# A change to a kernel

A Trainium2 kernel in raw Bass. Each change is traced through the code before it is run; then its result is given, and at the end why.

## The inputs

From the reference program:

~~~python
D_MODEL = 2048
BATCH = 1
SEQ = 512
DEPTH = 1
DEC_BATCH = 8
DEC_SEQ = 8
PAST_LEN = 4096
PAGE_SIZE = 128
HEAD_DIM = 128
N_Q_HEADS = 8
N_KV_HEADS = 2
ATTN_W = N_Q_HEADS * HEAD_DIM
KV_W = N_KV_HEADS * HEAD_DIM
LRU_W = D_MODEL // 2
N_LRU_BLOCKS = 8
LRU_BLOCK = LRU_W // N_LRU_BLOCKS
CONV_W = 4
LRU_C = 8.0
MIX_W = ATTN_W + LRU_W
IN_W = ATTN_W + 2 * KV_W + 2 * LRU_W
D_FF = 4 * D_MODEL
WINDOW = 128
ATTN_BLOCK = WINDOW
N_BUCKETS = 32
MAX_DISTANCE = 128
N_META = 16
EPS = 1e-6
kernel_name = "hymba_griffin_swa_sink_hybrid_step"
_drawn_inputs = setup_inputs
def setup_inputs(seed: int = 0) -> dict:
    key = jax.random.key(seed)
    ks = jax.random.split(key, 32)
    f32 = jnp.float32
    def nrm(k, shape, scale):
        return jax.random.normal(k, shape, f32) * scale
    kv_buf = min(WINDOW, PAST_LEN)
    u = jax.random.uniform(ks[15], (DEPTH, LRU_W), f32, 0.9, 0.999)
    a0 = u ** (1.0 / LRU_C)
    lru_lambda = jnp.log(a0) - jnp.log1p(-a0)
    return {
        "x_prompt": nrm(ks[0], (BATCH, SEQ, D_MODEL), 1.0),
        "x_sample": nrm(ks[1], (DEC_BATCH, DEC_SEQ, D_MODEL), 1.0),
        "cache_k_win": nrm(ks[2], (DEPTH, DEC_BATCH, kv_buf, N_KV_HEADS, HEAD_DIM), 1.0),
        "cache_v_win": nrm(ks[3], (DEPTH, DEC_BATCH, kv_buf, N_KV_HEADS, HEAD_DIM), 1.0),
        "state_conv": nrm(ks[4], (DEPTH, DEC_BATCH, CONV_W - 1, LRU_W), 1.0),
        "state_lru": nrm(ks[5], (DEPTH, DEC_BATCH, LRU_W), 0.5),
        "meta_tokens": nrm(ks[6], (N_META, D_MODEL), 1.0),
        "norm_mix_g": 1.0 + nrm(ks[7], (DEPTH, D_MODEL), 0.02),
        "w_in": nrm(ks[8], (DEPTH, D_MODEL, IN_W), D_MODEL ** -0.5),
        "conv_w": nrm(ks[9], (DEPTH, CONV_W, LRU_W), CONV_W ** -0.5),
        "conv_b": nrm(ks[10], (DEPTH, LRU_W), 0.01),
        "w_gate_a": nrm(ks[11], (DEPTH, N_LRU_BLOCKS, LRU_BLOCK, LRU_BLOCK), LRU_BLOCK ** -0.5),
        "b_gate_a": nrm(ks[12], (DEPTH, LRU_W), 0.01),
        "w_gate_x": nrm(ks[13], (DEPTH, N_LRU_BLOCKS, LRU_BLOCK, LRU_BLOCK), LRU_BLOCK ** -0.5),
        "b_gate_x": nrm(ks[14], (DEPTH, LRU_W), 0.01),
        "lru_lambda": lru_lambda,
        "attn_sinks": nrm(ks[16], (DEPTH, N_Q_HEADS), 1.0),
        "rel_bias": nrm(ks[17], (N_BUCKETS, N_Q_HEADS), 0.5),
        "attn_out_g": 1.0 + nrm(ks[18], (DEPTH, ATTN_W), 0.02),
        "rec_out_g": 1.0 + nrm(ks[19], (DEPTH, LRU_W), 0.02),
        "w_out": nrm(ks[20], (DEPTH, MIX_W, D_MODEL), MIX_W ** -0.5),
        "norm_mlp_g": 1.0 + nrm(ks[21], (DEPTH, D_MODEL), 0.02),
        "w_up": nrm(ks[22], (DEPTH, D_MODEL, D_FF), D_MODEL ** -0.5),
        "w_down": nrm(ks[23], (DEPTH, D_FF, D_MODEL), D_FF ** -0.5),
        "final_norm_g": 1.0 + nrm(ks[24], (D_MODEL,), 0.02),
    }
def setup_inputs(seed=0):
    import zlib
    import numpy as np
    out = dict(_drawn_inputs(seed))
    spreads = {}
    factors = {'b_gate_a': 24.069,
     'b_gate_x': 8.0,
     'attn_sinks': 8.0,
     'attn_out_g': 72.186,
     'rec_out_g': 68.452,
     'norm_mlp_g': 13.315,
     'final_norm_g': 22.616}
    for name, (base, spread) in spreads.items():
        noise = np.random.default_rng([zlib.crc32(name.encode()), seed]).standard_normal(out[name].shape)
        drawn = base * np.exp(spread * noise) if base else spread * noise
        out[name] = __import__('jax').numpy.asarray(drawn.astype(out[name].dtype))
    for name, factor in factors.items():
        out[name] = (out[name] * factor).astype(out[name].dtype)
    return out
~~~

## The kernel

This version passes the check below. Parts that the changes do not touch are left out, as marked.

~~~python
from contextlib import ExitStack
import numpy as np
import concourse.bass as bass
from concourse import mybir
F32 = mybir.dt.float32
F32R = mybir.dt.float32r
ALU = mybir.AluOpType
ACT = mybir.ActivationFunctionType
AX = mybir.AxisListType
P = 128
D_MODEL = 2048
SEQ = 512
META = 16
DEC_B = 8
DEC_T = 8
HEADS = 8
KV = 2
GQ = HEADS // KV
WINDOW = 128
LRU_W = 1024
NB = LRU_W // P
# ... lines 22 to 24 left out
BUCKETS = 32
EPS = 1e-6
TP = META + SEQ
TS = DEC_B * DEC_T
T = TP + TS
HALF = T // 2
TA = T - META
HA = TA // 2
KT = D_MODEL // P
BANK = 512
SEQ_S = HIST + DEC_T
CONV_IN = HIST + TP + DEC_B * SEQ_S
LT = CONV_IN - HIST
LH = LT // 2
S0 = TP + HIST
SLAB_K = 8
SLAB = SLAB_K * P
RING = 4
RAW = 2
SLABS_REC = 2 * NB * 2
SLABS_QKV = (HEADS + 2 * KV) * 2
SLABS_IN = SLABS_REC + SLABS_QKV
SLABS_OUT = KT * 2
FC = 8
CHUNKS = D_FF // P // FC
SLABS_CHUNK = FC * 2 + KT
S_OUT = SLABS_IN
S_MLP = SLABS_IN + SLABS_OUT
SLABS = S_MLP + CHUNKS * SLABS_CHUNK
# ... lines 54 to 59 stand in the diff
GELU_C = float(np.sqrt(2.0 / np.pi))
GELU_K = 0.044715 ** 0.5
_COLS = [("g_mix", KT), ("conv_w", CONV_W * NB), ("conv_b", NB), ("b_a", NB), ("b_x", NB), ("lam", NB),
         ("g_att", HEADS), ("g_rec", NB), ("g_mlp", KT), ("g_fin", KT), ("sink_p", HEADS), ("sink_s", KV),
# ... lines 64 to 69 left out
NPAR = _at
# ... lines 71 to 75 left out
        return 0, META + P, [(0, META, 0), (1, P, META)]
    return META + (i - 1) * P, 2 * P, [(i, P, 0), (i + 1, P, P)]
class Steps:
    def __init__(self, eng, sem):
# ... lines 80 to 89 stand in the diff
    gy_dram = nc.dram_tensor("gy_dram", [HEADS, P, GY], F32, kind="Internal")
    base = (nc.sbuf_base + 31) // 32 * 32
    TILE = T * 4
    top = [base]
# ... lines 94 to 99 left out
    def small(name, shape, dt=F32):
        return sb(name, shape, dt, region(4 * int(np.prod(shape))))
# ... lines 102 to 104 left out
    act_hi = sb("act_hi", [KT, T], F32R, reg_a)
    act_lo = sb("act_lo", [KT, T], F32R, reg_a + KT * TILE)
    w_raw = small("w_raw", [RAW, SLAB])
    w_hi = small("w_hi", [RING, SLAB_K, P], F32R)
    w_lo = small("w_lo", [RING, SLAB_K, P], F32R)
    par = small("par", [NPAR])
    con = small("con", [2, P])
    gate_w = small("gate_w", [2, P])
    rb = small("rb", [T])
    acc = small("acc", [T])
    sq = small("sq", [2, T])
    conv_out = small("conv_out", [NB, 9, HIST])
    lru_out = small("lru_out", [NB, 1 + DEC_B])
# ... lines 118 to 127 stand in the diff
    x_raw = sb("x_raw", [KT, T], F32, reg_x)
    h_res = sb("h_res", [KT, T], F32, reg_x)
    xp = sb("xp", [CONV_IN], F32, reg_x)
    LB = (CONV_IN * 4 + 31) // 32 * 32
# ... lines 132 to 155 left out
    oneh = sb("oneh", [GY], F32, reg_h + NB * TILE)
    relb = sb("relb", [HEADS], F32, reg_h + NB * TILE + 4 * GY)
    gym = sb("gym", [GY], F32, reg_h + NB * TILE + 4 * GY + 32)
    gy = sb("gy", [GY], F32, reg_h + NB * TILE + 8 * GY + 32)
    ps = ctx.enter_context(nc.psum_tensor("ps", [P, 8, BANK], F32))
    def sem(name):
        return ctx.enter_context(nc.semaphore(name))
    raw_landed = [sem(f"raw_landed{i}") for i in range(RAW)]
    x_landed = [sem(f"x_landed{i}") for i in range(8)]
    h_landed = [sem(f"h_landed{i}") for i in range(4)]
    par_landed = sem("par_landed")
    con_landed = sem("con_landed")
    rel_landed = sem("rel_landed")
    gate_landed = sem("gate_landed")
# ... lines 170 to 172 left out
    hi_ready = sem("hi_ready")
    lo_ready = sem("lo_ready")
    slab_used = sem("slab_used")
    group_out = sem("group_out")
    xhi_ready = sem("xhi_ready")
    xlo_ready = sem("xlo_ready")
    x_squared = sem("x_squared")
# ... lines 180 to 185 stand in the diff
    sp_exp = sem("sp_exp")
    sp_ready = sem("sp_ready")
    hist_ready = sem("hist_ready")
    pads_ready = sem("pads_ready")
# ... lines 190 to 197 left out
    tanh_x = sem("tanh_x")
# ... lines 199 to 202 left out
    rec_added = sem("rec_added")
    rec_scaled = sem("rec_scaled")
    vt_ready = sem("vt_ready")
    v_copied = sem("v_copied")
# ... lines 207 to 218 left out
    h_added = sem("h_added")
# ... lines 220 to 223 left out
    stored = sem("stored")
    dve_step = sem("dve_step")
    act_step = sem("act_step")
    pool_step = sem("pool_step")
    def col(name, i=0, n=1):
        a = COL[name][0]
        return par[:, a + i:a + i + n]
    def dcol(name, i):
        return par[:, bass.ds(i + COL[name][0], 1)]
    def acc_pair(b, width=HA):
        return ps[:, 2 * b:2 * b + 2, 0:width]
    def live(buf, k=None):
        return halves(buf[:, META:T] if k is None else buf[:, k, META:T])
# ... lines 237 to 248 left out
    def halves(ap):
        return ap.rearrange("p (h n) -> p h n", h=2)
    block = ctx.enter_context(nc.Block())
    @block.sync
    def _(sp):
        def raw_load(i, slot, wait):
            if wait:
                sp.wait_ge(hi_ready, i * RAW + (slot - 1))
                sp.wait_ge(lo_ready, i * RAW + (slot - 1))
# ... lines 258 to 278 stand in the diff
            sp.wait_ge(y_ready, m + 1)
            sp.dma_start(y_t[m], h_res[:, m, META:T]).then_inc(stored, 16)
# ... lines 281 to 315 stand in the diff
        def gates(n):
            pe.wait_ge(conv_ready, n + 1)
            pe.wait_ge(gate_landed, (n + 1) * 16)
            for gi in range(2):
                for half in range(2):
# ... lines 321 to 338 stand in the diff
        with pe.Fori(0, KV) as j:
            group(j * 2 + 2 * NB, j * 4 + SLABS_REC, 0, 0, act_hi, act_lo, meta=True)
            group(j * 2 + 2 * NB + 1, j * 4 + SLABS_REC + 2, 2, 1, act_hi, act_lo, meta=True)
# ... lines 342 to 348 stand in the diff
                nc.tensor.transpose(ps[:, 4 + i // 4, (i % 4) * P:(i % 4 + 1) * P],
# ... lines 350 to 359 stand in the diff
            kind, i, g = UNITS[u]
            b0 = 4 + 2 * (u % 2)
            if u >= 2:
                pe.wait_ge(exp_ready, u - 1)
            if kind == "prompt":
                k0, nk, _ = keys_of(i)
                for h in range(GQ):
                    ins = nc.tensor.matmul(ps[:, b0 + h // 2, (h % 2) * 2 * P:(h % 2) * 2 * P + nk],
                                           q[:, g * GQ + h, META + i * P:META + (i + 1) * P], kv[:, g, k0:k0 + nk],
                                           start=True, stop=True)
            else:
                nc.tensor.matmul(ps[:, b0, P:P + TS], q_s[:, g, i * P:(i + 1) * P], kv[:, g, TP:T],
                                 start=True, stop=True)
                for b in range(4):
                    ins = nc.tensor.matmul(ps[32 * b:32 * b + 32, b0, 0:P],
# ... lines 375 to 426 left out
            pe.wait_ge(xlo_ready, KT + 8 + k + 1)
        pe.wait_ge(pt_copied, NU)
        slab(S_OUT, 0, 0, act_hi, act_lo, 8, True, False, rec_ready_k)
# ... lines 430 to 436 stand in the diff
            for b in range(2):
                pe.wait_ge(group_out, j * 2 + G_OUT + b - 1)
                slab(j * 4 + S_OUT + 2 * b, 2 * b, b, act_hi, act_lo, 8, True, False)
                slab(j * 4 + S_OUT + 2 * b + 1, 2 * b + 1, b, act_hi, act_lo, 0, False, True)
# ... lines 441 to 451 stand in the diff
                pe.wait_ge(group_out, g + b - 1)
# ... lines 453 to 459 stand in the diff
            down_four(g1, s1, lambda k: pe.wait_ge(hid_ready, c * FC + k + 1))
            with pe.Fori(1, KT // 4) as m:
                down_four(g1 + m * 4, s1 + m * 4)
        chunk(0, True)
        with pe.Fori(1, CHUNKS) as c:
# ... lines 465 to 470 stand in the diff
        def w_high(s, slot, free=True):
            act.wait_ge(raw_landed[slot % RAW], s * 8 + (16 - 8 * (slot % RAW)))
            if free:
# ... lines 474 to 504 stand in the diff
            act.wait_ge(group_out, n * 2 + 1)
            act.wait_ge(hist_ready, n + 1)
            nc.scalar.activation(xc[:, :], xp[:, 0:LT], ACT.Identity, bias=dcol("conv_b", n),
                                 scale=dcol("conv_w", n)).then_inc(tap0_ready, 1)
# ... lines 509 to 517 left out
        def gates(n):
            act.wait_ge(gates_ready, n + 1)
            nc.scalar.activation(t_a[:, :].rearrange("p (h n) -> p h n", h=2), ps[:, 4:6, 0:LH], ACT.Tanh,
                                 bias=half_b[:, 0, bass.ds(n, 1)], scale=0.5).then_inc(tanh_a, 1)
            nc.scalar.activation(t_x[:, :].rearrange("p (h n) -> p h n", h=2), ps[:, 6:8, 0:LH], ACT.Tanh,
                                 bias=half_b[:, 1, bass.ds(n, 1)], scale=0.5).then_inc(tanh_x, 1)
            act.wait_ge(tanh_a, n + 1)
            nc.scalar.activation(t_a[:, :], t_a[:, :], ACT.Tanh, bias=sp2[:, bass.ds(n, 1)],
                                 scale=sp2[:, bass.ds(n, 1)]).then_inc(tau_ready, 1)
            act.wait_ge(tau_ready, n + 1)
            nc.scalar.activation(t_s[:, :], t_a[:, :], ACT.Sqrt).then_inc(sqrt_ready, 1)
        with act.Fori(0, NB) as n:
# ... lines 530 to 539 left out
            gates(n)
            act.dma_start(gate_w[:, :, :], w_gates[n + 1]).then_inc(gate_landed, 16)
            square_rec(n)
# ... lines 543 to 550 stand in the diff
        nc.scalar.activation(v_tok[0:META, 0, :, :], ps[0:META, 6, 0:KV * P].rearrange("p (g d) -> p g d", g=KV),
# ... lines 552 to 557 stand in the diff
        act.dma_start(lru_o, lru_out[:, :, :]).then_inc(stored, 16)
        act.dma_start(kv_t, kv[:, :, TP - WINDOW:T]).then_inc(stored, 16)
# ... lines 560 to 566 stand in the diff
                    act.dma_start(bias_s[32 * b:32 * b + 32, i, g, 0:P],
                                  bass.AP(gy_dram, g * GQ * P * GY + P - 1, [[P * GY, GQ], [GY - 1, DEC_T], [1, P]]))\
                        .then_inc(bias_landed, 16)
# ... lines 570 to 579 left out
        def exps(u):
            kind, i, g = UNITS[u]
            act.wait_ge(negmax_ready, u + 1)
            if kind == "prompt":
                nk = keys_of(i)[1]
                nc.scalar.activation(stat[:, u % 2, 4, :], stat[:, u % 2, 2, :], ACT.Exp).then_inc(act_step, 1)
                for h in range(GQ):
                    ins = nc.scalar.activation(probs[:, u % 2, h, 0:nk], probs[:, u % 2, h, 0:nk], ACT.Exp,
# ... lines 588 to 620 left out
        act.wait_ge(o_ready, NU)
        act.wait_ge(negmax_ready, NU)
        act.wait_ge(stored, 16 * 5)
# ... lines 624 to 630 stand in the diff
        def high_and_square(j):
            for b in range(2):
                w_high(j * 4 + S_OUT + 4 + 2 * b, 2 * b)
                w_high(j * 4 + S_OUT + 4 + 2 * b + 1, 2 * b + 1)
                act.wait_ge(group_out, j * 2 + G_OUT + b + 1)
                if isinstance(j, int) and j == 0:
                    nc.scalar.activation(sq[:, b, META:T], h_res[:, b, META:T], ACT.Square).then_inc(h_squared, 1)
                else:
                    act.wait_ge(h_added, j * 2 + b - 1)
                    nc.scalar.activation(sq[:, b, META:T], live_at(h_f, j * 2 + b), ACT.Square)\
                        .then_inc(h_squared, 1)
        high_and_square(0)
        with act.Fori(1, KT // 2) as j:
# ... lines 644 to 650 stand in the diff
        def chunk(c, last):
            s = c * SLABS_CHUNK + S_MLP
            with act.Fori(0, FC // 2) as f:
# ... lines 654 to 661 left out
            else:
                for m in range(KT):
                    if m + 4 < KT:
                        w_high(SLABS - KT + m + 4, m % 4)
                    act.wait_ge(group_out, G_MLP + CHUNKS * G_CHUNK - KT + m + 1)
                    act.wait_ge(h_added, KT + m - 1)
                    nc.scalar.activation(sq[:, m % 2, META:T], h_res[:, m, META:T], ACT.Square).then_inc(h_squared, 1)
# ... lines 669 to 675 stand in the diff
        def w_low(s, slot, free=True):
            pool.wait_ge(raw_landed[slot % RAW], s * 8 + (16 - 8 * (slot % RAW)))
            pool.wait_ge(hi_ready, s + 1)
            if free:
# ... lines 680 to 695 stand in the diff
        nc.gpsimd.tensor_copy(sample(xp, S0)[:, :, 0:HIST],
                              par[:, a:a + DEC_B * HIST].rearrange("p (b t) -> p b t", b=DEC_B)).then_inc(hist_ready, 1)
        def kept(n):
# ... lines 699 to 703 left out
        def add_rec(n, first):
# ... lines 705 to 708 left out
            else:
                pool.wait_ge(rec_added, n)
                nc.gpsimd.tensor_tensor(acc[:, META:T], acc[:, META:T], sq[:, 0, META:T], ALU.add).then_inc(rec_added, 1)
        def rec_block(n, first):
            for i in (4, 5):
                w_low(n * 4 + i, i % RING)
            kept(n)
            history(n + 1)
# ... lines 717 to 722 stand in the diff
        with pool.Fori(SLABS_REC // 4, SLABS_REC // 4 + KV) as j:
            for i in range(4):
                w_low(j * 4 + 4 + i, i)
        pool.wait_ge(rec_ready, NB)
        pool.memset(bias_s[:, :, :, :], MASKED).then_inc(pads_ready, 1)
        with pool.Fori(SLABS_REC // 4 + KV, SLABS_IN // 4) as j:
            for i in range(4):
                w_low(j * 4 + 4 + i, i)
        pool.wait_ge(group_out, G_OUT)
        for g in range(KV):
# ... lines 733 to 739 stand in the diff
                pool.wait_ge(xhi_ready, KT + u + 1)
                nc.gpsimd.tensor_tensor(act_lo[:, 8 + u, META:T], rec[:, u, META:T], act_hi[:, 8 + u, META:T].bitcast(F32),
                                        ALU.subtract).then_inc(xlo_ready, 1)
            kind, i, g = UNITS[u]
            pool.wait_ge(o_copied, u + 1)
            if kind == "prompt":
                c0, n = META + i * P, P
            else:
                c0, n = TP + 32 * i, 32
# ... lines 749 to 775 left out
        for m in range(KT):
# ... lines 777 to 779 left out
            if m == 0:
                pool.wait_ge(sums_ready, 4)
                nc.gpsimd.tensor_copy(acc[:, META:T], sq[:, 0, META:T]).then_inc(h_added, 1)
            else:
                pool.wait_ge(h_added, KT + m)
                nc.gpsimd.tensor_tensor(acc[:, META:T], acc[:, META:T], sq[:, m % 2, META:T], ALU.add).then_inc(h_added, 1)
    @block.vector
# ... lines 787 to 827 stand in the diff
            step.loop(n * STEPS_REC + first_base)
            dve.wait_ge(slab_used, n * 4 + 2)
            dve.wait_ge(hist_ready, n + 1)
            v.tensor_tensor(xp[:, HIST:HIST + HALF], ps[:, 0, 0:HALF], rb[:, 0:HALF], ALU.mult).then_inc(dve_step, 1)
            v.tensor_tensor(xp[:, HIST + HALF:HIST + TP], ps[:, 1, 0:TP - HALF], rb[:, HALF:TP], ALU.mult)\
                .then_inc(dve_step, 1)
# ... lines 834 to 839 left out
            for j in range(1, CONV_W):
                ins = v.scalar_tensor_tensor(xc[:, :], xp[:, j:j + LT], dcol("conv_w", n + j * NB), xc[:, :],
# ... lines 842 to 879 left out
        step.base, step.k = first_base + NB * STEPS_REC, 0
        with dve.Fori(0, KV) as j:
            for b in range(2):
# ... lines 883 to 889 stand in the diff
        with dve.Fori(0, HEADS // 2) as j:
            for b in range(2):
                dve.wait_ge(slab_used, j * 4 + SLABS_REC + 4 * KV + 2 * b + 2)
                v.tensor_tensor(halves(live_at(q_f, j * 2 + b)), acc_pair(b), live(rb), ALU.mult).then_inc(group_out, 1)
# ... lines 894 to 896 left out
        def front(u):
# ... lines 898 to 903 left out
            st = stat[:, u % 2]
            if kind == "prompt":
                off = 2 * P - nk
                s_in = ps[:, b0:b0 + 2, :].rearrange("p c (h n) -> p (c h) n", h=2)[:, :, 0:nk]
                bias, sink = bias_p[:, g * GQ:(g + 1) * GQ, off:off + nk], col("sink_p", g * GQ, GQ)
                dst = probs[:, u % 2, :, 0:nk]
# ... lines 910 to 932 left out
        def out(u):
# ... lines 934 to 938 left out
            else:
                c0 = TP + 32 * i
# ... lines 941 to 943 left out
        for u in range(NU + 2):
            if u < NU:
                front(u)
            if 1 <= u <= NU:
                norm(u - 1)
            if u >= 2:
# ... lines 950 to 956 stand in the diff
                v.scalar_tensor_tensor(q[:, k + 1, META:T], q[:, k + 1, META:T], col("g_att", k + 1), rn[:, META:T], ALU.mult, ALU.mult)\
                    .then_inc(att_scaled, 1)
            dve.wait_ge(att_scaled, k + 1)
            dve.wait_ge(xhi_ready, KT + NB + k + 1)
            v.tensor_tensor(act_lo[:, k, META:T], q[:, k, META:T], act_hi[:, k, META:T].bitcast(F32), ALU.subtract).then_inc(xlo_ready, 1)
# ... lines 962 to 966 left out
        with dve.Fori(1, KT // 2) as j:
            for b in range(2):
                dve.wait_ge(slab_used, j * 4 + S_OUT + 2 * b + 2)
                tile = halves(live_at(h_f, j * 2 + b))
                v.tensor_tensor(tile, acc_pair(b), tile, ALU.add).then_inc(group_out, 1)
        for k in range(KT):
# ... lines 973 to 979 stand in the diff
                    dve.wait_ge(slab_used, c * SLABS_CHUNK + f * 4 + (S_MLP + 2 * b + 2))
                    v.scalar_tensor_tensor(live(mlp_a), acc_pair(b), 0.0, live(rb), ALU.max, ALU.mult)\
                        .then_inc(group_out, 1)
                    dve.wait_ge(square_ready, c * FC + f * 2 + b + 1)
                    hi, lo = live_at(hid_hi_f, f * 2 + b), live_at(hid_lo_f, f * 2 + b)
                    v.tensor_copy(hi, mlp_b[:, META:T]).then_inc(hid_split, 1)
                    dve.wait_ge(hid_split, c * FC + f * 2 + b + 1)
                    v.tensor_tensor(lo, mlp_b[:, META:T], hi.bitcast(F32), ALU.subtract).then_inc(hid_ready, 1)
            with dve.Fori(0, KT // 2) as m:
                for b in range(2):
                    dve.wait_ge(slab_used, c * SLABS_CHUNK + m * 2 + (S_MLP + 2 * FC + b + 1))
                    tile = halves(live_at(h_f, m * 2 + b))
# ... lines 992 to 998 stand in the diff
    return ctx
def _rel_bucket(n):
    exact = BUCKETS // 2
# ... lines 1002 to 1009 left out
def kernel(x_prompt, x_sample, cache_k_win, cache_v_win, state_conv, state_lru, meta_tokens, norm_mix_g, w_in, conv_w,
# ... lines 1011 to 1014 left out
    A = np.asarray
# ... lines 1016 to 1019 left out
    def slab_rows(t, ks, m):
        return t[ks, m].transpose(1, 0, 2).reshape(1, P, SLAB)
    w_i, w_o, w_u, w_d = (tiles(A(w)[0]) for w in (w_in, w_out, w_up, w_down))
    n_att = HEADS + 2 * KV
    lo8, hi8 = list(range(8)), list(range(8, 16))
# ... lines 1025 to 1031 stand in the diff
        slabs += [slab_rows(w_o, hi8, m), slab_rows(w_o, lo8, m)]
    for ch in range(CHUNKS):
        for f in range(FC):
            slabs += [slab_rows(w_u, lo8, ch * FC + f), slab_rows(w_u, hi8, ch * FC + f)]
# ... lines 1036 to 1051 left out
    parts = {"g_mix": per_channel(norm_mix_g), "conv_w": per_channel(A(conv_w)[0]), "conv_b": per_channel(conv_b),
# ... lines 1053 to 1056 left out
    params = c(np.concatenate([parts[n] for n, _ in _COLS], axis=1))
# ... lines 1058 to 1066 left out
    w_gates = c(np.concatenate([gw, gw[:1]]))
# ... lines 1068 to 1086 left out
    kp, ks = windows(kvw[:, :KV])
# ... lines 1088 to 1094 left out
~~~

## The check

Each version is built for the chip and then run in the instruction-level simulator with its race detector on. The run must end, and the outputs must be finite and agree with the reference within bounds. A version can fail by a data race, a semaphore race, a deadlock, NaN or inf, wrong values, a read of memory that it has not written, or a refusal by the build. The simulator fills memory that was never written with NaN and refuses most reads of bytes that still belong to an earlier tile. The race detector takes semaphore waits and drains, with what follows from them, as order. Queue order serves between TensorE's matmuls and transposes, except in the row-tile case below; on another engine it does not order a compute instruction's write after an earlier compute instruction's read, whatever the distance. It also counts as data races, when nothing orders them, two engines on one PSUM bank and 32-partition quadrant, reads included; two matmuls from different row tiles of one tiling mode into one bank and quadrant; and two Pool instructions in which different Q7 cores both read or both write the same 16 partitions, the cores being counted from each operand's start partition. A wait on an engine's compute instruction covers its earlier compute instructions. Most reads of SBUF or PSUM bytes last written under another tensor's name are refused, padding included.

## Change 1, to the kernel above

~~~diff
--- before.py
+++ after.py
@@ -54,6 +54,8 @@
 G_OUT = 2 * NB + HEADS + 2 * KV
 G_MLP = G_OUT + KT
 G_CHUNK = FC + KT
+X_POOL = 5
+NBLK = 5
 SCALE = 128 ** -0.5
 MASKED = -1e30
 GY = 384
@@ -80,10 +82,12 @@
         self.eng, self.sem, self.base, self.k = eng, sem, 0, 0
     def loop(self, base):
         self.base, self.k = base, 0
+    def wait(self):
+        self.eng.wait_ge(self.sem, self.base + self.k)
     def __call__(self, ins):
         self.k += 1
         ins.then_inc(self.sem, 1)
-        self.eng.wait_ge(self.sem, self.base + self.k)
+        self.wait()
 def hymba_layer(nc, weights, x_t, params, consts, rel_bias, onehot, gy_mask, w_gates, cache_kt, cache_v,
                 cache_k_rows, cache_v_rows, y_t, kv_t, conv_o, lru_o, keep_k, keep_v):
     ctx = ExitStack()
@@ -118,10 +122,11 @@
     sp2 = small("sp2", [NB])
     spt = small("spt", [4, NB])
     half_b = small("half_b", [2, NB])
-    eps_t = small("eps_t", [1])
     mlp_a = small("mlp_a", [T])
     mlp_b = small("mlp_b", [T])
     rn = mlp_a
+    diag = mlp_b
+    nrm = small("nrm", [4, NBLK])
     stat = small("stat", [2, 6, GQ])
     assert top[0] <= nc.sbuf_usable_end, top[0] - nc.sbuf_usable_end
     ident, ones = con[:, 0, :], con[:, 1, :]
@@ -180,6 +185,11 @@
     x_added = sem("x_added")
     sums_ready = sem("sums_ready")
     root_ready = sem("root_ready")
+    var_ready = sem("var_ready")
+    diag_ready = sem("diag_ready")
+    spread_ready = sem("spread_ready")
+    x_pool_summed = sem("x_pool_summed")
+    sp_atanh = sem("sp_atanh")
     rb_ready = sem("rb_ready")
     gy_ps_ready = sem("gy_ps_ready")
     gy_ready = sem("gy_ready")
@@ -258,21 +268,25 @@
             sp.dma_start(w_raw[:, slot, :], weights_v[i, slot]).then_inc(raw_landed[slot], 16)
         weights_v = weights.rearrange("(i j) p n -> i j p n", j=RAW)
         x_v = x_t.rearrange("(k p) t -> p k t", p=P)
-        sp.dma_start(x_raw[:, 0:2, :], x_v[:, 0:2, :]).then_inc(x_landed[0], 16)
+        def x_load(i):
+            sp.dma_start(x_raw[:, 2 * i:2 * i + 2, :], x_v[:, 2 * i:2 * i + 2, :]).then_inc(x_landed[i], 16)
+        sp.dma_start(par[:, :], params).then_inc(par_landed, 16)
         raw_load(0, 0, False)
-        sp.dma_start(par[:, :], params).then_inc(par_landed, 16)
+        x_load(0)
+        raw_load(0, 1, False)
+        for i in range(1, 5):
+            x_load(i)
         sp.dma_start(con[:, :, :], consts).then_inc(con_landed, 16)
-        for i in range(1, 8):
-            sp.dma_start(x_raw[:, 2 * i:2 * i + 2, :], x_v[:, 2 * i:2 * i + 2, :]).then_inc(x_landed[i], 16)
-            if i == 1:
-                raw_load(0, 1, False)
-        sp.dma_start(gate_w[:, :, :], w_gates[0]).then_inc(gate_landed, 16)
+        raw_load(1, 0, True)
+        x_load(5)
+        raw_load(1, 1, True)
+        x_load(6)
+        x_load(7)
         sp.dma_start(oneh[0:BUCKETS, :], onehot).then_inc(rel_landed, 16)
         sp.dma_start(relb[0:BUCKETS, :], rel_bias).then_inc(rel_landed, 16)
         sp.dma_start(gym[0:HEADS, :], gy_mask).then_inc(rel_landed, 16)
-        sp.dma_start(keep_k, cache_k_rows).then_inc(stored, 16)
-        sp.dma_start(keep_v, cache_v_rows).then_inc(stored, 16)
-        with sp.Fori(1, SLABS // RAW) as i:
+        sp.dma_start(gate_w[:, :, :], w_gates[0]).then_inc(gate_landed, 16)
+        with sp.Fori(2, SLABS // RAW) as i:
             for j in range(RAW):
                 raw_load(i, j, True)
         for m in range(KT):
@@ -281,35 +295,42 @@
         sp.wait_ge(stored, 16 * (2 + KT + 3))
     @block.tensor
     def _(pe):
+        def products(slot, k, buf, hi, lo, kk, first, last, meta=False):
+            c0, width = (0, HALF) if meta else (META, HA)
+            wh, wl = w_hi[:, slot, k, :], w_lo[:, slot, k, :]
+            for part, (w, act) in enumerate(((wh, hi), (wh, lo), (wl, hi))):
+                for half in range(2):
+                    ins = nc.tensor.matmul(ps[:, 2 * buf + half, 0:width], w,
+                                           act[:, kk, c0 + half * width:c0 + (half + 1) * width],
+                                           start=first and part == 0, stop=last and part == 2)
+            return ins
         def slab(s, slot, buf, hi, lo, k0, first, last, ready=None, meta=False):
-            c0, width = (0, HALF) if meta else (META, HA)
             pe.wait_ge(hi_ready, s + 1)
             pe.wait_ge(lo_ready, s + 1)
             for k in range(SLAB_K):
                 if ready is not None:
                     ready(k)
-                wh, wl = w_hi[:, slot, k, :], w_lo[:, slot, k, :]
-                for part, (w, act) in enumerate(((wh, hi), (wh, lo), (wl, hi))):
-                    for half in range(2):
-                        st = first and k == 0 and part == 0
-                        en = last and k == SLAB_K - 1 and part == 2
-                        ins = nc.tensor.matmul(ps[:, 2 * buf + half, 0:width], w,
-                                               act[:, k0 + k, c0 + half * width:c0 + (half + 1) * width],
-                                               start=st, stop=en)
-                if k == SLAB_K - 1:
-                    ins.then_inc(slab_used, 1)
+                ins = products(slot, k, buf, hi, lo, k0 + k, first and k == 0, last and k == SLAB_K - 1, meta)
+            ins.then_inc(slab_used, 1)
         def group(g, s, slot, buf, hi, lo, ready=None, wait=True, meta=False):
             if wait:
                 pe.wait_ge(group_out, g - 1)
             slab(s, slot, buf, hi, lo, 0, True, False, ready, meta)
             slab(s + 1, slot + 1, buf, hi, lo, 8, False, True, None if ready is None else (lambda k: ready(8 + k)), meta)
-        def token_sums(src, meta=False, bank=4):
-            c0, width = (0, HALF) if meta else (META, HA)
-            for half in range(2):
-                ins = nc.tensor.matmul(ps[:, bank + half, 0:width], ones,
-                                       src[:, c0 + half * width:c0 + (half + 1) * width],
-                                       start=True, stop=True)
+        def token_sums(*parts, meta=False):
+            c0 = 0 if meta else META
+            for t in range(NBLK):
+                c = c0 + t * P if t < NBLK - 1 else T - P
+                for j, part in enumerate(parts):
+                    ins = nc.tensor.matmul(ps[:, 7, BANK - 8 + t:BANK - 7 + t], part[:, c:c + P], ones[:, 0:1],
+                                           start=j == 0, stop=j == len(parts) - 1)
             ins.then_inc(sums_ready, 1)
+        def spread(n, meta=False):
+            rest = T - (0 if meta else META) - BANK
+            pe.wait_ge(diag_ready, n + 1)
+            nc.tensor.matmul(ps[:, 5, :], ones, diag[:, 0:BANK], start=True, stop=True)
+            nc.tensor.matmul(ps[:, 6, 0:rest], ones, diag[:, BANK:BANK + rest], start=True, stop=True)\
+                .then_inc(spread_ready, 1)
         def xready(k):
             pe.wait_ge(xhi_ready, k + 1)
             pe.wait_ge(xlo_ready, k + 1)
@@ -321,18 +342,34 @@
                     ins = nc.tensor.matmul(ps[:, 4 + 2 * gi + half, 0:LH], gate_w[:, gi, :],
                                            xc[:, half * LH:(half + 1) * LH], start=True, stop=True)
             ins.then_inc(gates_ready, 1)
-        group(0, 0, 0, 0, act_hi, act_lo, ready=xready, wait=False, meta=True)
-        group(1, 2, 2, 1, act_hi, act_lo, wait=False)
-        pe.wait_ge(con_landed, 16)
-        pe.wait_ge(x_added, KT)
-        token_sums(acc, meta=True)
+        for k in range(KT):
+            xready(k)
+            if k == KT - 2:
+                pe.wait_ge(con_landed, 16)
+                pe.wait_ge(x_added, KT - X_POOL)
+                pe.wait_ge(x_pool_summed, X_POOL)
+                token_sums(acc, mlp_a, meta=True)
+            for b in range(2):
+                s = k // SLAB_K * 2 + b
+                if k % SLAB_K == 0:
+                    pe.wait_ge(hi_ready, s + 1)
+                    pe.wait_ge(lo_ready, s + 1)
+                ins = products(s, k % SLAB_K, b, act_hi, act_lo, k, k == 0, k == KT - 1, b == 0)
+                if k % SLAB_K == SLAB_K - 1:
+                    ins.then_inc(slab_used, 1)
         pe.wait_ge(rel_landed, 48)
-        nc.tensor.matmul(ps[0:HEADS, 6, 0:GY], relb[0:BUCKETS, :], oneh[0:BUCKETS, :],
+        nc.tensor.matmul(ps[0:HEADS, 4, 0:GY], relb[0:BUCKETS, :], oneh[0:BUCKETS, :],
                          start=True, stop=True).then_inc(gy_ps_ready, 1)
+        spread(0, meta=True)
+        pe.wait_ge(group_out, 1)
+        slab(4, 0, 0, act_hi, act_lo, 0, True, False, meta=True)
         pe.wait_ge(rb_ready, 1)
         pe.wait_ge(gy_ready, 1)
         gates(0)
-        with pe.Fori(1, NB) as n:
+        slab(5, 1, 0, act_hi, act_lo, 8, False, True, meta=True)
+        group(3, 6, 2, 1, act_hi, act_lo)
+        gates(1)
+        with pe.Fori(2, NB) as n:
             group(n * 2, n * 4, 0, 0, act_hi, act_lo, meta=True)
             group(n * 2 + 1, n * 4 + 2, 2, 1, act_hi, act_lo)
             gates(n)
@@ -342,7 +379,7 @@
         pe.wait_ge(rec_added, NB)
         token_sums(acc)
         pe.wait_ge(group_out, 2 * NB + 2 * KV)
-        pe.wait_ge(root_ready, 2)
+        pe.wait_ge(tanh_x, NB)
         for b in range(SEQ // P):
             for g in range(KV):
                 i = b * KV + g
@@ -350,10 +387,18 @@
                                     kv[:, KV + g, META + b * P:META + (b + 1) * P], ident)
         for g in range(KV):
             nc.tensor.transpose(ps[0:META, 6, g * P:(g + 1) * P], kv[:, KV + g, 0:META], ident)
+        pe.wait_ge(var_ready, 2)
         for g in range(KV):
             ins = nc.tensor.transpose(ps[0:TS, 7, g * P:(g + 1) * P], kv[:, KV + g, TP:T], ident)
         ins.then_inc(vt_ready, 1)
-        with pe.Fori(KV, KV + HEADS // 2) as j:
+        g0, s0 = 2 * NB + 2 * KV, SLABS_REC + 4 * KV
+        pe.wait_ge(group_out, g0 - 1)
+        slab(s0, 0, 0, act_hi, act_lo, 0, True, False)
+        pe.wait_ge(v_copied, 3)
+        spread(1)
+        slab(s0 + 1, 1, 0, act_hi, act_lo, 8, False, True)
+        group(g0 + 1, s0 + 2, 2, 1, act_hi, act_lo)
+        with pe.Fori(KV + 1, KV + HEADS // 2) as j:
             group(j * 2 + 2 * NB, j * 4 + SLABS_REC, 0, 0, act_hi, act_lo)
             group(j * 2 + 2 * NB + 1, j * 4 + SLABS_REC + 2, 2, 1, act_hi, act_lo)
         def scores(u):
@@ -430,7 +475,7 @@
         pe.wait_ge(o_added, NU)
         token_sums(acc)
         pe.wait_ge(o_copied, NU)
-        slab(S_OUT + 1, 1, 1, act_hi, act_lo, 8, True, False)
+        slab(S_OUT + 1, 1, 1, act_hi, act_lo, 8, True, False, lambda k: spread(2) if k == 4 else None)
         slab(S_OUT + 2, 2, 0, act_hi, act_lo, 0, False, True, att_ready_k)
         slab(S_OUT + 3, 3, 1, act_hi, act_lo, 0, False, True)
         with pe.Fori(1, KT // 2) as j:
@@ -441,11 +486,8 @@
         def hready(k):
             pe.wait_ge(xhi_ready, 2 * KT + k + 1)
             pe.wait_ge(xlo_ready, 2 * KT + k + 1)
-        def up_pair(g, s, first=False):
-            group(g, s, 0, 0, act_hi, act_lo, ready=hready if first else None)
-            if first:
-                pe.wait_ge(h_added, KT)
-                token_sums(acc)
+        def up_pair(g, s):
+            group(g, s, 0, 0, act_hi, act_lo)
             group(g + 1, s + 2, 2, 1, act_hi, act_lo)
         def down_four(g, s, ready=None):
             for b in range(4):
@@ -453,7 +495,13 @@
                 slab(s + b, b, b % 2, hid_hi, hid_lo, 0, True, True, ready if b == 0 else None)
         def chunk(c, first):
             if first:
-                up_pair(G_MLP, S_MLP, True)
+                group(G_MLP, S_MLP, 0, 0, act_hi, act_lo, ready=hready)
+                pe.wait_ge(h_added, KT)
+                token_sums(acc)
+                pe.wait_ge(group_out, G_MLP)
+                slab(S_MLP + 2, 2, 1, act_hi, act_lo, 0, True, False)
+                spread(3)
+                slab(S_MLP + 3, 3, 1, act_hi, act_lo, 8, False, True)
             with pe.Fori(1 if first else 0, FC // 2) as f:
                 up_pair(c * G_CHUNK + f * 2 + G_MLP, c * SLABS_CHUNK + f * 4 + S_MLP)
             g1, s1 = c * G_CHUNK + (G_MLP + FC), c * SLABS_CHUNK + (S_MLP + 2 * FC)
@@ -465,6 +513,7 @@
             chunk(c, False)
         pe.wait_ge(h_added, 2 * KT)
         token_sums(acc)
+        spread(4)
     @block.scalar
     def _(act):
         step = Steps(act, act_step)
@@ -474,31 +523,25 @@
                 act.wait_ge(slab_used, s - (RING - 1))
             nc.scalar.activation(w_hi[:, slot, :, :], w_raw[:, slot % RAW, :].rearrange("p (k n) -> p k n", k=SLAB_K),
                                  ACT.Copy).then_inc(hi_ready, 1)
-        def root(n, width, dst, meta=False):
-            act.wait_ge(sums_ready, n + 1)
-            nc.scalar.activation(halves(dst[:, :]) if meta else live(dst), ps[:, 4:6, 0:HALF if meta else HA], ACT.Sqrt, bias=eps_t[:, :],
-                                 scale=1.0 / width).then_inc(root_ready, 1)
-        act.wait_ge(par_landed, 16)
+        def root(n):
+            act.wait_ge(var_ready, n + 1)
+            nc.scalar.activation(nrm[:, 0, :], nrm[:, 1, :], ACT.Sqrt).then_inc(root_ready, 1)
+        act.wait_ge(sp_exp, 1)
+        nc.scalar.activation(spt[:, 1, :], spt[:, 0, :], ACT.Exp).then_inc(sp_exp, 1)
+        w_high(0, 0, False)
         for k in range(KT):
             if k % 2 == 0:
                 act.wait_ge(x_landed[k // 2], 16)
             nc.scalar.activation(act_hi[:, k, :], x_raw[:, k, :], ACT.Copy, scale=col("g_mix", k))\
                 .then_inc(xhi_ready, 1)
-            if k == 0:
-                w_high(0, 0, False)
-            if k == 4:
-                w_high(1, 1, False)
-            if k == 12:
-                w_high(2, 2, False)
-        for k in range(KT):
-            if k >= 2:
-                act.wait_ge(x_added, k - 1)
-            nc.scalar.activation(sq[:, k % 2, :], x_raw[:, k, :], ACT.Square).then_inc(x_squared, 1)
-        act.wait_ge(sp_exp, 1)
-        nc.scalar.activation(spt[:, 1, :], spt[:, 0, :], ACT.Exp).then_inc(sp_exp, 1)
-        w_high(3, 3, False)
-        act.wait_ge(pads_ready, 1)
-        root(0, D_MODEL, rb, True)
+            if k in (0, 6, 9):
+                w_high({0: 1, 6: 2, 9: 3}[k], {0: 1, 6: 2, 9: 3}[k], False)
+            if k >= X_POOL:
+                j = k - X_POOL
+                if j >= 2:
+                    act.wait_ge(x_added, j - 1)
+                nc.scalar.activation(sq[:, j % 2, :], x_raw[:, k, :], ACT.Square).then_inc(x_squared, 1)
+        root(0)
         act.wait_ge(gy_ready, 1)
         act.dma_start(gy_dram.ap(), gy[0:HEADS, :].rearrange("h (o y) -> h o y", o=1).to_broadcast([HEADS, P, GY])).then_inc(gy_stored, 16)
         def tap0(n):
@@ -543,8 +586,7 @@
         with act.Fori(SLABS_REC // 4, SLABS_REC // 4 + KV) as j:
             for i in range(4):
                 w_high(j * 4 + 4 + i, i)
-        act.wait_ge(rec_added, NB)
-        root(1, LRU_W, rn)
+        root(1)
         act.wait_ge(vt_ready, 1)
         nc.scalar.activation(v_tok[:, 1:5, :, :].rearrange("p b g d -> p (b g d)").rearrange("p (c n) -> p c n", c=2),
                              ps[:, 4:6, :], ACT.Copy).then_inc(v_copied, 1)
@@ -552,6 +594,8 @@
                              ACT.Copy).then_inc(v_copied, 1)
         nc.scalar.activation(v_tok[0:TS, 5, :, :], ps[0:TS, 7, 0:KV * P].rearrange("p (g d) -> p g d", g=KV),
                              ACT.Copy).then_inc(v_copied, 1)
+        act.dma_start(keep_k, cache_k_rows).then_inc(stored, 16)
+        act.dma_start(keep_v, cache_v_rows).then_inc(stored, 16)
         act.wait_ge(xr_kept, NB)
         act.dma_start(conv_o, conv_out[:, :, :, :]).then_inc(stored, 16)
         act.wait_ge(rec_ready, NB)
@@ -560,7 +604,7 @@
         act.wait_ge(gy_stored, 16)
         act.dma_start(bias_p[:, :, :], bass.AP(gy_dram, P - 1, [[GY - 1, P], [P * GY, HEADS], [1, 2 * P]]))\
             .then_inc(bias_landed, 16)
-        act.wait_ge(pads_ready, 2)
+        act.wait_ge(pads_ready, 1)
         for g in range(KV):
             for b in range(4):
                 for i in range(2):
@@ -624,7 +668,7 @@
         x_v = x_t.rearrange("(k p) t -> p k t", p=P)
         for i in range(4):
             act.dma_start(h_res[:, 4 * i:4 * i + 4, META:T], x_v[:, 4 * i:4 * i + 4, META:T]).then_inc(h_landed[i], 16)
-        root(2, LRU_W, rn)
+        root(2)
         for k in range(HEADS):
             act.wait_ge(att_scaled, k + 1)
             nc.scalar.activation(act_hi[:, k, META:T], q[:, k, META:T], ACT.Copy).then_inc(xhi_ready, 1)
@@ -644,7 +688,7 @@
             high_and_square(j)
         for k in range(KT):
             nc.scalar.activation(act_hi[:, k, META:T], h_res[:, k, META:T], ACT.Copy, scale=col("g_mlp", k)).then_inc(xhi_ready, 1)
-        root(3, D_MODEL, rb)
+        root(3)
         def square_hid(g):
             act.wait_ge(group_out, g + 1)
             nc.scalar.activation(mlp_b[:, META:T], mlp_a[:, META:T], ACT.Square).then_inc(square_ready, 1)
@@ -669,7 +713,7 @@
         with act.Fori(0, CHUNKS - 1) as c:
             chunk(c, False)
         chunk(CHUNKS - 1, True)
-        root(4, D_MODEL, rb)
+        root(4)
     @block.gpsimd
     def _(pool):
         step = Steps(pool, pool_step)
@@ -680,16 +724,39 @@
                 pool.wait_ge(slab_used, s - (RING - 1))
             nc.gpsimd.tensor_tensor(w_lo[:, slot, :, :], w_raw[:, slot % RAW, :].rearrange("p (k n) -> p k n", k=SLAB_K),
                                     w_hi[:, slot, :, :].bitcast(F32), ALU.subtract).then_inc(lo_ready, 1)
-        pool.memset(eps_t[:, :], EPS).then_inc(pads_ready, 1)
-        for s in range(4):
-            w_low(s, s, False)
+        pool.wait_ge(sp_atanh, 1)
+        g = nc.gpsimd
+        for d in (15, 13, 11, 9, 7, 5, 3, 1):
+            step(g.tensor_tensor(spt[:, 0, :], spt[:, 0, :], spt[:, 3, :], ALU.mult))
+            step(g.tensor_scalar(spt[:, 0, :], spt[:, 0, :], 1.0 / d, None, ALU.add))
+        step(g.tensor_tensor(spt[:, 0, :], spt[:, 0, :], spt[:, 1, :], ALU.mult))
+        step(g.tensor_scalar(spt[:, 0, :], spt[:, 0, :], 4.0, None, ALU.mult))
+        g.tensor_tensor(sp2[:, :], spt[:, 0, :], spt[:, 2, :], ALU.add).then_inc(sp_ready, 1)
+        def square_x(k):
+            if k % 2 == 0:
+                pool.wait_ge(x_landed[k // 2], 16)
+            if k == 0:
+                g.tensor_tensor(mlp_a[:, :], x_raw[:, k, :], x_raw[:, k, :], ALU.mult).then_inc(x_pool_summed, 1)
+            else:
+                pool.wait_ge(x_pool_summed, k)
+                step(g.tensor_tensor(mlp_b[:, :], x_raw[:, k, :], x_raw[:, k, :], ALU.mult))
+                g.tensor_tensor(mlp_a[:, :], mlp_a[:, :], mlp_b[:, :], ALU.add).then_inc(x_pool_summed, 1)
+        pool.wait_ge(lo_ready, 1)
+        w_low(1, 1, False)
+        square_x(0)
+        square_x(1)
+        w_low(2, 2, False)
+        w_low(3, 3, False)
+        for k in range(2, X_POOL):
+            square_x(k)
         def history(n):
             a = COL["hist"][0]
             nc.gpsimd.tensor_copy(sample(xp, S0)[:, :, 0:HIST],
                                   par[:, bass.ds(n * (DEC_B * HIST) + a, DEC_B * HIST)].rearrange(
                                       "p (b t) -> p b t", b=DEC_B)).then_inc(hist_ready, 1)
         pool.wait_ge(par_landed, 16)
-        pool.wait_ge(x_squared, KT)
+        pool.wait_ge(x_squared, KT - X_POOL)
+        pool.wait_ge(x_pool_summed, X_POOL)
         pool.wait_ge(xlo_ready, KT)
         step(nc.gpsimd.memset(xp[:, 0:HIST], 0.0))
         a = COL["hist"][0]
@@ -717,6 +784,8 @@
             for i in (6, 7):
                 w_low(n * 4 + i, i % RING)
             add_rec(n, first)
+        step.loop(step.k)
+        pool_base = step.base
         rec_block(0, True)
         with pool.Fori(1, NB) as n:
             rec_block(n, False)
@@ -733,7 +802,7 @@
             nc.gpsimd.tensor_copy(
                 q_s[:, g, :].rearrange("p (b h t) -> p b h t", b=DEC_B, h=GQ),
                 q[:, g * GQ:(g + 1) * GQ, TP:T].rearrange("p h (b t) -> p b h t", b=DEC_B)).then_inc(qs_ready, 1)
-        step.loop(step.k + NB)
+        step.loop(pool_base + NB)
         pool.wait_ge(sums_ready, 2)
         for u in range(NU):
             if u < NB:
@@ -787,41 +856,63 @@
     def _(dve):
         step = Steps(dve, dve_step)
         v = nc.vector
-        def rsqrt(n, dst, c0=META):
+        def rsqrt(n, width, dst, meta=False):
+            c0 = 0 if meta else META
+            rest = T - c0 - BANK
+            var, r, a = nrm[:, 1, :], nrm[:, 2, :], nrm[:, 3, :]
+            dve.wait_ge(sums_ready, n + 1)
+            v.tensor_scalar(var, ps[:, 7, BANK - 8:BANK - 8 + NBLK], 1.0 / width, EPS, ALU.mult, ALU.add)\
+                .then_inc(var_ready, 1)
+            dve.wait_ge(var_ready, n + 1)
             dve.wait_ge(root_ready, n + 1)
-            v.reciprocal(dst[:, c0:T], dst[:, c0:T]).then_inc(rb_ready, 1)
+            step(v.reciprocal(r, nrm[:, 0, :]))
+            step(v.scalar_tensor_tensor(a, var, -0.5, r, ALU.mult, ALU.mult))
+            step(v.tensor_tensor(a, a, r, ALU.mult))
+            step(v.scalar_tensor_tensor(r, a, 1.5, r, ALU.add, ALU.mult))
+            v.tensor_tensor(diag[:, BANK:BANK + rest], ident[:, P - rest:P], r[:, NBLK - 1:NBLK].to_broadcast([P, rest]),
+                            ALU.mult).then_inc(dve_step, 1)
+            step.k += 1
+            v.tensor_tensor(diag[:, 0:BANK].rearrange("p (b n) -> p b n", n=P),
+                            ident.rearrange("p (o n) -> p o n", o=1).to_broadcast([P, NBLK - 1, P]),
+                            r[:, 0:NBLK - 1].rearrange("p (b o) -> p b o", o=1).to_broadcast([P, NBLK - 1, P]),
+                            ALU.mult).then_inc(diag_ready, 1)
+            dve.wait_ge(spread_ready, n + 1)
+            v.tensor_copy(dst[:, c0 + BANK:T], ps[:, 6, 0:rest]).then_inc(dve_step, 1)
+            step.k += 1
+            v.tensor_copy(dst[:, c0:c0 + BANK], ps[:, 5, :]).then_inc(rb_ready, 1)
+            step.wait()
             dve.wait_ge(rb_ready, n + 1)
         dve.wait_ge(par_landed, 16)
+        step(v.tensor_scalar(spt[:, 2, :], col("lam", 0, NB), -1.0, None, ALU.mult))
+        v.tensor_tensor(spt[:, 0, :], col("lam", 0, NB), spt[:, 2, :], ALU.min).then_inc(sp_exp, 1)
+        v.tensor_scalar(half_b[:, 0, :], col("b_a", 0, NB), 0.5, None, ALU.mult).then_inc(dve_step, 1)
+        v.tensor_scalar(half_b[:, 1, :], col("b_x", 0, NB), 0.5, None, ALU.mult).then_inc(dve_step, 1)
+        step.k += 2
+        dve.wait_ge(sp_exp, 2)
+        step(v.tensor_scalar(spt[:, 3, :], spt[:, 1, :], 2.0, None, ALU.add))
+        step(v.reciprocal(spt[:, 3, :], spt[:, 3, :]))
+        step(v.memset(spt[:, 0, :], 1.0 / 17.0))
+        step(v.tensor_scalar(spt[:, 2, :], spt[:, 2, :], 0.0, 2.0, ALU.max, ALU.mult))
+        step(v.tensor_tensor(spt[:, 1, :], spt[:, 1, :], spt[:, 3, :], ALU.mult))
+        v.tensor_tensor(spt[:, 3, :], spt[:, 1, :], spt[:, 1, :], ALU.mult).then_inc(sp_atanh, 1)
+        dve.wait_ge(hi_ready, 1)
+        v.tensor_tensor(w_lo[:, 0, :, :], w_raw[:, 0, :].rearrange("p (k n) -> p k n", k=SLAB_K),
+                        w_hi[:, 0, :, :].bitcast(F32), ALU.subtract).then_inc(lo_ready, 1)
         for k in range(KT):
             dve.wait_ge(xhi_ready, k + 1)
             v.scalar_tensor_tensor(act_lo[:, k, :], x_raw[:, k, :], col("g_mix", k), act_hi[:, k, :].bitcast(F32),
                                    ALU.mult, ALU.subtract).then_inc(xlo_ready, 1)
-        for k in range(KT):
-            dve.wait_ge(x_squared, k + 1)
-            if k == 0:
+            j = k - X_POOL
+            if j >= 0:
+                dve.wait_ge(x_squared, j + 1)
+            if j == 0:
                 v.tensor_copy(acc[:, :], sq[:, 0, :]).then_inc(x_added, 1)
-            else:
-                dve.wait_ge(x_added, k)
-                v.tensor_tensor(acc[:, :], acc[:, :], sq[:, k % 2, :], ALU.add).then_inc(x_added, 1)
-        step(v.tensor_scalar(spt[:, 2, :], col("lam", 0, NB), -1.0, None, ALU.mult))
-        v.tensor_tensor(spt[:, 0, :], col("lam", 0, NB), spt[:, 2, :], ALU.min).then_inc(sp_exp, 1)
-        dve.wait_ge(sp_exp, 2)
-        step(v.tensor_scalar(spt[:, 3, :], spt[:, 1, :], 2.0, None, ALU.add))
-        step(v.reciprocal(spt[:, 3, :], spt[:, 3, :]))
-        step(v.tensor_tensor(spt[:, 1, :], spt[:, 1, :], spt[:, 3, :], ALU.mult))
-        step(v.tensor_tensor(spt[:, 3, :], spt[:, 1, :], spt[:, 1, :], ALU.mult))
-        step(v.memset(spt[:, 0, :], 1.0 / 17.0))
-        for d in (15, 13, 11, 9, 7, 5, 3, 1):
-            step(v.tensor_tensor(spt[:, 0, :], spt[:, 0, :], spt[:, 3, :], ALU.mult))
-            step(v.tensor_scalar(spt[:, 0, :], spt[:, 0, :], 1.0 / d, None, ALU.add))
-        step(v.tensor_tensor(spt[:, 0, :], spt[:, 0, :], spt[:, 1, :], ALU.mult))
-        step(v.tensor_scalar(spt[:, 2, :], spt[:, 2, :], 0.0, 2.0, ALU.max, ALU.mult))
-        step(v.scalar_tensor_tensor(sp2[:, :], spt[:, 0, :], 4.0, spt[:, 2, :], ALU.mult, ALU.add))
-        step(v.tensor_scalar(half_b[:, 0, :], col("b_a", 0, NB), 0.5, None, ALU.mult))
-        v.tensor_scalar(half_b[:, 1, :], col("b_x", 0, NB), 0.5, None, ALU.mult).then_inc(sp_ready, 1)
-        rsqrt(0, rb, 0)
+            elif j > 0:
+                dve.wait_ge(x_added, j)
+                v.tensor_tensor(acc[:, :], acc[:, :], sq[:, j % 2, :], ALU.add).then_inc(x_added, 1)
+        rsqrt(0, D_MODEL, rb, True)
         dve.wait_ge(gy_ps_ready, 1)
-        v.tensor_tensor(gy[0:HEADS, :], ps[0:HEADS, 6, 0:GY], gym[0:HEADS, :], ALU.add).then_inc(gy_ready, 1)
+        v.tensor_tensor(gy[0:HEADS, :], ps[0:HEADS, 4, 0:GY], gym[0:HEADS, :], ALU.add).then_inc(gy_ready, 1)
         STEPS_REC = 18
         first_base = step.k
         def rec_block(n):
@@ -883,7 +974,7 @@
                 dve.wait_ge(slab_used, j * 4 + SLABS_REC + 2 * b + 2)
                 v.tensor_tensor(halves(kv_f[:, bass.ds((j * 2 + b) * T, T)]), acc_pair(b, HALF),
                                 halves(rb[:, :]), ALU.mult).then_inc(group_out, 1)
-        rsqrt(1, rn)
+        rsqrt(1, LRU_W, rn)
         with dve.Fori(0, NB) as n:
             tile = live_at(rec_f, n)
             v.scalar_tensor_tensor(tile, tile, dcol("g_rec", n), rn[:, META:T], ALU.mult, ALU.mult).then_inc(rec_scaled, 1)
@@ -950,7 +1041,7 @@
                 if u == 2 + NU_PROMPT:
                     dve.wait_ge(qs_ready, KV)
                 out(u - 2)
-        rsqrt(2, rn)
+        rsqrt(2, LRU_W, rn)
         v.scalar_tensor_tensor(q[:, 0, META:T], q[:, 0, META:T], col("g_att", 0), rn[:, META:T], ALU.mult, ALU.mult).then_inc(att_scaled, 1)
         for k in range(HEADS):
             if k + 1 < HEADS:
@@ -973,7 +1064,7 @@
             dve.wait_ge(xhi_ready, 2 * KT + k + 1)
             v.scalar_tensor_tensor(act_lo[:, k, META:T], h_res[:, k, META:T], col("g_mlp", k), act_hi[:, k, META:T].bitcast(F32),
                                    ALU.mult, ALU.subtract).then_inc(xlo_ready, 1)
-        rsqrt(3, rb)
+        rsqrt(3, D_MODEL, rb)
         def chunk(c):
             with dve.Fori(0, FC // 2) as f:
                 for b in range(2):
@@ -992,7 +1083,7 @@
                     v.tensor_tensor(tile, acc_pair(b), tile, ALU.add).then_inc(group_out, 1)
         with dve.Fori(0, CHUNKS) as c:
             chunk(c)
-        rsqrt(4, rb)
+        rsqrt(4, D_MODEL, rb)
         for k in range(KT):
             v.scalar_tensor_tensor(h_res[:, k, META:T], h_res[:, k, META:T], col("g_fin", k), rb[:, META:T], ALU.mult, ALU.mult)\
                 .then_inc(y_ready, 1)
@@ -1025,7 +1116,8 @@
     slabs = []
     order = [m for n in range(NB) for m in (n_att + n, n_att + NB + n)]
     order += list(range(HEADS, n_att)) + list(range(HEADS))
-    for m in order:
+    slabs += [slab_rows(w_i, ks, m) for ks in (lo8, hi8) for m in order[:2]]
+    for m in order[2:]:
         slabs += [slab_rows(w_i, lo8, m), slab_rows(w_i, hi8, m)]
     slabs += [slab_rows(w_o, hi8, 0), slab_rows(w_o, hi8, 1), slab_rows(w_o, lo8, 0), slab_rows(w_o, lo8, 1)]
     for m in range(2, KT):
~~~

### Trace

1. Hunks in order.
 - Constants `X_POOL`, `NBLK`; `Steps.wait` split out.
 - `eps_t` goes; `nrm` [4,5] arrives; `diag = mlp_b`. Five new semaphores.
 - SP: load order, `Fori(2, ...)`, `keep_k`/`keep_v` leave for ACT.
 - PE: `products`; `token_sums` into bank 7 columns 504..508; `spread` into banks 5 and 6; first two groups interleaved; gy matmul moves from bank 6 to 4; `slab(4..)` before `gates(0)`; `tanh_x`, `var_ready`, `v_copied` waits; `spread(1..4)`.
 - ACT: `root` on `nrm`; Exp first; squares only for k>=5; `pads_ready` 2→1.
 - Pool: softplus series, squares 0..4 into `mlp_a`, `w_low` 1..3, `pool_base`.
 - DVE: new `rsqrt`, early softplus part, slab 0's low part, merged loop.
 - Host: first four slabs reordered.

2. Shapes: T=592, HALF=296, HA=288, KT=16, NB=8. With meta, block starts are 0,128,256,384 and T-P=464; `rest`=80. `ident[:, P-rest:P]` starts at row 48, token 464+48=512, the first token of `diag[:, BANK:]`. Without meta: starts 16,144,272,400,464, rest 64, row 64 is token 528=16+512. `diag` needs at most 592 columns, the size of `mlp_b`. The overlap of the last two blocks is harmless. Algebra: a=-0.5·var·r², r=(a+1.5)r, one Newton step to 1/sqrt(var); `var` includes EPS. Values agree.

3. Bits in bank 7: each column has `start=j == 0`, then j=1 adds. A later column's start clears bits of the bank, not data, as the Trainium skill says under PSUM; the earlier column is already finished. `spread` inside `slab(S_OUT + 1, ...)` at k=4 uses banks 5 and 6 while the open group is in 2 and 3. Closed. Each operand of `token_sums` and `spread` is fp32; one tensor input from PSUM in the `var` instruction; Pool instructions touch SBUF only.

4. Opening loads. Could SP, ACT, Pool and DVE form a cycle? DVE waits `par_landed`, first DMA, and raises `sp_exp` to 1; ACT raises it to 2; DVE goes on to `sp_atanh`. ACT's `w_high(0)` gives `hi_ready` 1, DVE's low part `lo_ready` 1. Pool waits `lo_ready` 1 before `w_low(1)`, so the two writers of that semaphore are ordered. SP's `raw_load(1,0)` needs hi 1 and lo 1; `raw_load(1,1)` needs both at 2: `w_high(1)` follows k=0 and `w_low(1)` precedes the squares. ACT's k=6 and k=9 need x_landed[3] and [4], loaded before those raw loads. `w_high(3)` precedes k=10, whose x_load(5) is before `raw_load(1,1)`. No wait there points to PE. Raw wait values: s=2 gives 32, s=3 gives 24+8=32. Right.

5. Squares: ACT j=0..10, DVE adds 11 times; PE waits `x_added` 11 and `x_pool_summed` 5. ACT waits `x_added` j-1 before reusing `sq[j%2]`. Pool: `mlp_b` is rewritten after `x_pool_summed` k, so after the previous add. At k=14 PE needs DVE's k=15, which needs only ACT. No cycle. The `x_raw` region: Pool's memset of `xp` waits `x_squared` 11, `x_pool_summed` 5, `xlo_ready` 16, which covers each reader.

6. Softplus split. DVE's `half_b` writes carry dve_step with `k += 2`, and the next `step` waits for them before `sp_atanh`. Pool's `sp_ready` therefore covers both `sp2` and `half_b`. The Horner order is unchanged. Does the new `g = nc.gpsimd` clash with `for g in range(KV)`? Every `g.` call, `square_x` included, runs before that loop. Closed.

7. First groups. Host order is m0 lo, m1 lo, m0 hi, m1 hi; PE uses s = k//8*2+b: k=0 slots 0,1; k=8 slots 2,3. `slab_used` reaches 2 after k=7, before group 0 is complete, yet `rec_block(0)` waits `slab_used` only `n * 4 + 2`=2. Does DVE read banks 0 and 1 too early? It passes `rsqrt(0)` first: `dve.wait_ge(spread_ready, n + 1)`, and `spread(0)` is issued after the whole k loop; a wait on a PE instruction covers its earlier ones. Closed.

8. `rsqrt(0)` on PSUM. DVE reads bank 7 after `sums_ready` 1; PE's next bank 7 write is `gates(0)`, behind `rb_ready` 1. Bank 4: `gy_ready`. Banks 5, 6: `rb_ready` is on the last copy and covers the bank 6 one. `ident` on DVE: PE waited `con_landed` before `sums_ready`. `diag` over Pool's `mlp_b`: PE had waited `x_pool_summed` 5. Both diag parts precede `diag_ready`.
 dve_step: four `step`s, two counted increments, then `step.wait()`; six, matching k. ACT's `nrm[:, 0]` write follows `var_ready` n+1, long after the reciprocal of n; DVE's `var` rewrite follows `root_ready` n.

9. `slab(4, ...)` before `gates(0)`: it waits `group_out` 1 (buffer 0 free) and hi/lo 5. Pool does `w_low` 4 and 5 at the head of its block. Where ACT issues `w_high(4)` relative to its own `gates(0)` is in lines left out; were it behind, a cycle would arise, but no printed line shows it. Then slab 5, group 3 and gates 1; loop from n=2 starts at group 4, slab 8. Counts fit.

10. `rsqrt(1)`. PE: `rec_added` 8, sums into bank 7, whose last reader, ACT's tanh_x, feeds those sums. `tanh_x` 8 also covers tanh_a for banks 4..6. Transposes into bank 7 wait `var_ready` 2. g0=20, s0=40; wait 19. ACT's j=8,9 loop issues w_high 36..43 before `root(1)`, Pool the same low parts, so slab 40 is ready. `spread(1)` waits `v_copied` 3, ACT's reads of banks 4..7. Loop resumes j=3: group 22, slab 44. `rn` = `mlp_a`: its reader, `token_sums(acc, mlp_a)`, ended by `sums_ready` 1.

11. `rsqrt(2)`: PE starts `spread(2)` inside slab S_OUT+1; DVE needs `root_ready` 3, and ACT's `root(2)` follows waits on earlier attention work only. `rsqrt(3)`: slabs S_MLP+2 and +3 come from `high_and_square(7)` (28+4+2=34, S_OUT+34=S_MLP+2), before `root(3)`. The wait `group_out >= G_MLP` is g-1. `rsqrt(4)`: DVE's last `mlp_b` read carries `hid_ready`, PE waits it, DVE waits `slab_used`; the `diag` write is ordered. `rb` likewise.

12. Counters. `stored` reaches 80 from five ACT DMAs; ACT waits 16*5, SP's final count is unchanged. `pads_ready` has one increment left, awaited as 1. pool_step: 18 + 4 + 1 = 23 at `step.loop(step.k)`, then `pool_base + NB`=31, if the rec blocks still add one each as the old `step.k + NB` implies; the bodies of `kept` and `add_rec` are left out. Space: `nrm` costs 80 bytes before rounding, `eps_t` goes; growth is tiny.

13. Weighing: no printed line yields a fault. The riskiest access is DVE's read of banks 0 and 1 after `slab_used` 2, closed by `dve.wait_ge(spread_ready, n + 1)`. Remaining doubt lies in the unseen place of `w_high(4)` and the unseen Pool steps. Forecast: the version passes.

Verdict before the run: it passes the check (chance of passing: 83 in 100).

### Result

The version passed the check.

## Why change 1 passed

A near version failed with a data race:

~~~text
PsumBankConflict: PSUM bank conflict (core 0): Activation READ(ps) and the earlier DVE READ(ps) both use PSUM bank 7, partitions 0-31, and nothing orders them: the earlier instruction is DVE instruction #39 and engine Activation is only synchronized with DVE instructions through #38.
[cut]
~~~

From that version to this one (the hunks that bear on the fault; 8 others are left out):

~~~diff
--- before.py
+++ after.py
@@ -187,4 +186,5 @@
     sums_ready = sem("sums_ready")
     root_ready = sem("root_ready")
+    var_ready = sem("var_ready")
     diag_ready = sem("diag_ready")
     spread_ready = sem("spread_ready")
@@ -388,4 +388,5 @@
         for g in range(KV):
             nc.tensor.transpose(ps[0:META, 6, g * P:(g + 1) * P], kv[:, KV + g, 0:META], ident)
+        pe.wait_ge(var_ready, 2)
         for g in range(KV):
             ins = nc.tensor.transpose(ps[0:TS, 7, g * P:(g + 1) * P], kv[:, KV + g, TP:T], ident)
@@ -523,8 +524,7 @@
             nc.scalar.activation(w_hi[:, slot, :, :], w_raw[:, slot % RAW, :].rearrange("p (k n) -> p k n", k=SLAB_K),
                                  ACT.Copy).then_inc(hi_ready, 1)
-        def root(n, width):
-            act.wait_ge(sums_ready, n + 1)
-            nc.scalar.activation(nrm[:, 0, :], ps[:, 7, BANK - 8:BANK - 8 + NBLK], ACT.Sqrt, bias=eps_t[:, :],
-                                 scale=1.0 / width).then_inc(root_ready, 1)
+        def root(n):
+            act.wait_ge(var_ready, n + 1)
+            nc.scalar.activation(nrm[:, 0, :], nrm[:, 1, :], ACT.Sqrt).then_inc(root_ready, 1)
         act.wait_ge(sp_exp, 1)
         nc.scalar.activation(spt[:, 1, :], spt[:, 0, :], ACT.Exp).then_inc(sp_exp, 1)
@@ -864,6 +862,7 @@
             var, r, a = nrm[:, 1, :], nrm[:, 2, :], nrm[:, 3, :]
             dve.wait_ge(sums_ready, n + 1)
-            v.tensor_scalar(var, ps[:, 7, BANK - 8:BANK - 8 + NBLK], 1.0 / width, EPS, ALU.mult, ALU.add).then_inc(dve_step, 1)
-            step.k += 1
+            v.tensor_scalar(var, ps[:, 7, BANK - 8:BANK - 8 + NBLK], 1.0 / width, EPS, ALU.mult, ALU.add)\
+                .then_inc(var_ready, 1)
+            dve.wait_ge(var_ready, n + 1)
             dve.wait_ge(root_ready, n + 1)
             step(v.reciprocal(r, nrm[:, 0, :]))
~~~

The near version broke at the new use of bank 7. The row sums feed a square root on ScalarE and a scaling on VectorE. In the near version, `root` read `ps[:, 7, BANK - 8:BANK - 8 + NBLK]` after `sums_ready`, and `rsqrt` read the same columns after the same semaphore. That ordered both behind the matmuls, but not behind each other.

The message names that pair: an Activation read against a DVE read of `ps`. Counting DVE's printed instructions before `rsqrt(0)` gives 10 for the softplus and `half_b` part, 1 for slab 0's low part, and 16 + 11 in the loop, 38 in all. Instruction #39 is then likely the `var` read.

In this version VectorE alone reads the sums. It writes `nrm[:, 1, :]` with `.then_inc(var_ready, 1)`, and ScalarE does `act.wait_ge(var_ready, n + 1)` and reads SBUF. `pe.wait_ge(var_ready, 2)` also holds the bank 7 transposes behind the second read; dropping that line alone is not run.

The deciding rule is the check's: two engines on one bank and quadrant, reads included. The Trainium skill's PSUM page agrees for trn2. In the kernel before the change, only `root` is printed reading these sums, then in banks 4 and 5.

The trace in hindsight. Step 8 decided it, with step 10 for the transposes. Step 8 gives DVE's bank 7 read and ACT's `var_ready` wait, but never asks whether ScalarE and VectorE might read the bank together, so the real risk is only partly closed; step 13 names banks 0 and 1 as riskiest.

Step 3, "the open group is in 2 and 3": `slab(S_OUT, 0, 0, act_hi, act_lo, 8, True, False, rec_ready_k)` leaves a group open in banks 0 and 1 too; neither meets banks 5 and 6.
Step 5, "DVE adds 11 times": one `tensor_copy` and ten adds make the 11 increments.
Step 8, "long after the reciprocal of n": `root(n)` follows the reciprocal of n-1; that of n waits for it.
Step 10, "covers tanh_a for banks 4..6": `tanh_a` comes from the read of banks 4 and 5; bank 6 is read by the `tanh_x` instruction itself.
Step 11, "earlier attention work only": `root(2)` also follows `act.wait_ge(stored, 16 * 5)`, a wait on five output DMAs.

Steps 9, 10 and 12 leaned on left-out lines. The pass shows that `w_high(4)` makes no cycle and that the Pool step count causes no failure in the simulator.

To carry over. When a change moves a matmul result to one PSUM bank and two engines consume it, check that their reads are ordered against each other, not only behind the matmul; handing the value on through SBUF with a semaphore does it.
